# A change to a kernel

A Trainium2 kernel in raw Bass. Each change is traced through the code before it is run; then its result is given, and at the end why.

## The inputs

From the reference program:

~~~python
D_MODEL = 1024
BATCH = 1
SEQ = 512
DEPTH = 1
DEC_BATCH = 8
DEC_SEQ = 4
PAST_LEN = 2048
PAGE_SIZE = 128
HEAD_DIM = 64
RWKV_HEADS = D_MODEL // (2 * HEAD_DIM)
C_A = RWKV_HEADS * HEAD_DIM
R_DECAY = 32
R_ICLR = 32
R_GATE = 96
RW_IN = 3 * C_A + R_DECAY + R_ICLR + R_GATE
NSA_HEADS = D_MODEL // (2 * HEAD_DIM)
NSA_KV_HEADS = 2
NSA_GROUP = NSA_HEADS // NSA_KV_HEADS
C_B = NSA_HEADS * HEAD_DIM
KV_W = 2 * NSA_KV_HEADS * HEAD_DIM
CMP_LEN = 32
CMP_STRIDE = 16
CMP_RATIO = CMP_LEN // CMP_STRIDE
CMP_HIDDEN = HEAD_DIM
SEL_BLOCK = 64
N_SEL = 16
WINDOW = 512
Q_BLOCK = 64
OFF_Q = RW_IN
OFF_KVC = OFF_Q + C_B
OFF_KVS = OFF_KVC + KV_W
OFF_KVW = OFF_KVS + KV_W
OFF_NG = OFF_KVW + KV_W
OFF_MG = OFF_NG + 3 * NSA_HEADS
N_IN = OFF_MG + 2 * D_MODEL
N_GROUPS = 4
EXPERTS_PER_GROUP = 8
N_EXPERTS = N_GROUPS * EXPERTS_PER_GROUP
TOP_K = 2
D_EXPERT = D_MODEL // 2
MOE_BLOCK = 128
RMS_EPS = 1e-6
GN_EPS = 64e-5
NEG_INF = -1e30
FORCE_SCORE = 1e6
F32 = jnp.float32
~~~

The reference program's inputs, by name, type and shape:

~~~text
x_prompt: float32 [1, 512, 1024]
x_sample: float32 [8, 4, 1024]
cache_cmp_kv: float32 [1, 160, 128, 2, 2, 64]
cache_slc_kv: float32 [1, 160, 128, 2, 2, 64]
cache_win_kv: float32 [1, 8, 512, 2, 2, 64]
state_wkv: float32 [1, 8, 8, 64, 64]
state_shift: float32 [1, 8, 1696]
page_table: int32 [8, 16]
norm1: float32 [1, 1024]
w_in: float32 [1, 1024, 5048]
mu_shift: float32 [1, 1696]
w0: float32 [1, 512]
w_decay_up: float32 [1, 32, 512]
a0: float32 [1, 512]
w_iclr_up: float32 [1, 32, 512]
w_gate_up: float32 [1, 96, 512]
k_k: float32 [1, 512]
k_a: float32 [1, 512]
r_k: float32 [1, 8, 64]
ln_x_w: float32 [1, 512]
ln_x_b: float32 [1, 512]
q_norm: float32 [1, 64]
kc_norm: float32 [1, 64]
ks_norm: float32 [1, 64]
kw_norm: float32 [1, 64]
cmp_pe_k: float32 [1, 32, 64]
cmp_w1_k: float32 [1, 32, 64, 64]
cmp_b1_k: float32 [1, 64]
cmp_w2_k: float32 [1, 64, 64]
cmp_pe_v: float32 [1, 32, 64]
cmp_w1_v: float32 [1, 32, 64, 64]
cmp_b1_v: float32 [1, 64]
cmp_w2_v: float32 [1, 64, 64]
w_branch_a: float32 [1, 512, 1024]
w_branch_b: float32 [1, 512, 1024]
w_out: float32 [1, 1024, 1024]
norm2: float32 [1, 1024]
w_route_group: float32 [1, 1024, 4]
b_route_group: float32 [1, 4]
w_route_expert: float32 [1, 1024, 32]
b_route_expert: float32 [1, 32]
w_exp_gate: float32 [1, 32, 1024, 512]
w_exp_up: float32 [1, 32, 1024, 512]
w_exp_down: float32 [1, 32, 512, 1024]
~~~

## The kernel

This version passes the check below. Parts that the changes do not touch are left out, as marked.

~~~python
from contextlib import ExitStack
import concourse.bass as bass
from concourse import mybir
import numpy as np
F32 = mybir.dt.float32
F32R = mybir.dt.float32r
I32 = mybir.dt.int32
U32 = mybir.dt.uint32
ALU = mybir.AluOpType
ACT = mybir.ActivationFunctionType
AX_X = mybir.AxisListType.X
P = 128
D = 1024
KC = D // P
TPR, NB, TS = 512, 8, 4
TSM = NB * TS
T = TPR + TSM
TH = T // 2
HD = 64
RW_IN = 1696
CH = 64
NCH = TPR // CH + 1
TP = NCH * CH
LV = 5
PAGE, NPAGES, PAST = 128, 16, 2048
NKC_P = (TPR - 32) // 16 + 1
# ... lines 27 to 29 left out
NE, CAP = 32, 64
# ... lines 31 to 34 left out
RMS_EPS, GN_EPS = 1e-6, 64e-5
# ... lines 36 to 39 left out
def shape_constants():
# ... lines 41 to 51 left out
    c["eye2"] = (s == t)
    lv = []
    for l in range(1, LV + 1):
        b = 2 ** l
        lv.append((s // (2 * b) == t // (2 * b)) & (s // b % 2 == 0) & (t // b % 2 == 1))
    c["levels"] = np.concatenate(lv, 1)
# ... lines 58 to 64 stand in the diff
    b4, g, m, st = p // 32, p // 16 % 2, p // 4 % 4, p % 4
    nb = np.arange(TSM)
    new = [(nb[None, :] // TS == (4 * h + b4)[:, None]) & (nb[None, :] % TS <= st[:, None]) for h in range(2)]
    c["new_s"] = np.concatenate([np.where(x, 0.0, NEG) for x in new], 1)
    c["win_old"] = np.where(np.arange(TS)[None, :] > st[:, None], 0.0, NEG)
    c["sumheads"] = (b4[:, None] == b4[None, :]) & (g[:, None] == g[None, :]) & (st[:, None] == st[None, :])
    n = np.arange(P)[:, None] * 16
# ... lines 72 to 85 left out
    out, at, cols = {}, 0, []
# ... lines 87 to 92 left out
CONST_AT, CONSTS = shape_constants()
# ... lines 94 to 105 left out
        self.eng, self.sem, self.n = eng, sem, 0
# ... lines 107 to 114 left out
def project_inputs(nc, io, PS, sem, cst, z, scr):
    with ExitStack() as ctx:
        def t(name, shape, dt=F32):
# ... lines 118 to 135 left out
        for s, (kind, width, src) in enumerate(slabs):
# ... lines 137 to 148 left out
        FIRST = 4
# ... lines 150 to 160 left out
        root_in, root_out = sem("p1_root_in"), sem("p1_root_out")
# ... lines 162 to 177 left out
        with nc.Block() as block:
            @block.sync
            def _(sp):
# ... lines 181 to 188 left out
                for s in range(1, len(slabs)):
# ... lines 190 to 194 left out
                    kind, wd, src = slabs[s]
# ... lines 196 to 241 left out
            def _(pe):
                for i, (s, kind, a, m, b) in enumerate(units):
# ... lines 244 to 254 left out
                    if kind == "T":
                        src = xg if k < FIRST else hT
# ... lines 257 to 288 left out
            def _(act):
# ... lines 290 to 294 left out
                def root(k):
                    m, nh, lo = norm_rows(k)
                    act.wait_ge(root_in, k + 2)
                    nc.scalar.activation(ssh[m, 0:nh], ssh[m, 0:nh], ACT.Sqrt).then_inc(root_out, 1)
                act.wait_ge(zeroed, 1)
                for i, (s, kind, a, m, b) in enumerate(units):
# ... lines 301 to 309 left out
                    if a == 4:
                        rows = slice(0, P)
                        if kind == "kvwg":
                            rows = slice(0, 64)
                            nc.scalar.activation(gate[64:96, k % NEV, :], quarter_psum(i)[64:96, 0:24], ACT.Sigmoid).then_inc(gated, 1)
                        nc.scalar.activation(ev[rows, k % NEV, 0:P], quarter_psum(i)[rows], ACT.Copy).then_inc(evac_act, 1)
                    elif kind == "kvwg":
                        nc.scalar.activation(gate[0:m, k % NEV, :], unit_psum(i)[:, 256:280], ACT.Sigmoid).then_inc(gated, 1)
# ... lines 318 to 326 left out
            def _(dve):
# ... lines 328 to 331 left out
                    nc.vector.tensor_scalar(xg[:, c, :], xT[:, c, :], io["P"]("norm1", c), None, ALU.mult).then_inc(xg_ready, 1)
# ... lines 333 to 338 left out
                dve.sem_inc(root_in, 1)
                dve.wait_ge(root_out, 1)
# ... lines 341 to 353 left out
                for i, (s, kind, a, m, b) in enumerate(units):
# ... lines 355 to 371 left out
                    dve.sem_inc(root_in, 1)
                    dve.wait_ge(root_out, k + 2)
# ... lines 374 to 377 left out
def compress_weights(hold):
    def part(at, width):
        return hold[:, at:at + width]
    return (part(0, 4096).rearrange("p (k l f) -> p k l f", k=2, l=32), part(4096, 256).rearrange("p (k n) -> p k n", k=2),
            part(4352, 64).rearrange("p (k l) -> p k l", k=2), part(4416, HD))
def gate_rows(io, u, n=1):
    return io["y2_dram"].rearrange("r n -> (r n)").rearrange("(u p t) -> p u t", p=P, t=T)[:, u:u + n]
def rwkv(nc, io, PS, sem, cst, z, hold, table, scr):
    Pm = io["P"]
    with ExitStack() as ctx:
        def t(name, shape, dt=F32):
            return ctx.enter_context(nc.sbuf_tensor(name, shape, dt))
        zrk = hold[:].rearrange("p (c s) -> p c s", c=8)
        zvl = t("r_zvl", [P, 6, TP])
        r_, k_, v_ = zrk[:, 0:4, :], zrk[:, 4:8, :], zvl[:, 0:4, :]
# ... lines 393 to 395 left out
        sp2 = t("r_sp2", [P, 4, TP])
        lw, a_, L, kk = z[:, 0:4, :], z[:, 4:8, :], z[:, 8:12, :], sp2[:, :, :]
        g_ = t("r_g", [P, 4, TP])
# ... lines 399 to 401 left out
        BD = t("r_BD", [P, 4, TP])
        KD = t("r_KD", [P, 4, TP])
        E3 = t("r_E3", [P, 4, TP])
        tw, sg = E3[0:32, 0, 0:T], E3[0:96, 1, 0:T]
# ... lines 406 to 410 left out
        wc = t("r_wc", [P, 4, NCH - 1 + NB])
# ... lines 412 to 418 left out
        def part(width):
            taken[0] += width
            return scr[:, taken[0] - width:taken[0]]
        tok = [part(768).rearrange("p (k a s) -> p k a s", k=3, a=4),
               spare[:, 0:768].rearrange("p (k a s) -> p k a s", k=3, a=4)]
        spare2 = z[:, 8:14, :].rearrange("p a s -> p (a s)")
        G = [part(1024).rearrange("p (k a b s) -> p k a b s", k=2, a=4, b=2)] + [ap.rearrange("p (k a b s) -> p k a b s", k=2, a=4, b=2)
                                               for ap in (spare[:, 768:1792], spare2[:, 0:1024])]
        TB = [part(512).rearrange("p (a b s) -> p a b s", a=4, b=2)] + [ap.rearrange("p (a b s) -> p a b s", a=4, b=2)
                                              for ap in (spare[:, 1792:2304], spare2[:, 1024:1536])]
        NT = [part(4 * LV * CH).rearrange("p (a l s) -> p a l s", a=4, l=LV),
              spare2[:, 1536:1536 + 4 * LV * CH].rearrange("p (a l s) -> p a l s", a=4, l=LV)]
        X = sp2
        U0 = part(256).rearrange("p (a s) -> p a s", a=4)
        U = part(256).rearrange("p (a s) -> p a s", a=4)
        S = t("r_S", [P, 4, HD])
# ... lines 435 to 442 stand in the diff
        mixed, lora_in, lora_mm = sem("r_mixed"), sem("r_lora_in"), sem("r_lora_mm")
        lora_out, kk2_ready, kk_mm, kk_used = sem("r_lora_out"), sem("r_kk2"), sem("r_kkmm"), sem("r_kkused")
        L_ready, exps, ops_ready, e3_free = sem("r_L"), sem("r_exps"), sem("r_ops"), sem("r_e3free")
        bonus_in, bonus_mm, bonus_out = sem("r_bonus_in"), sem("r_bonus_mm"), sem("r_bonus_out")
        gram, gram_out, tok_out = sem("r_gram"), sem("r_gram_out"), sem("r_tok_out")
        x_mm, x_out = (sem("r_xa_mm"), sem("r_xb_mm")), (sem("r_xa_out"), sem("r_xb_out"))
        t_mm, t_out = (sem("r_ta_mm"), sem("r_tb_mm")), (sem("r_ta_out"), sem("r_tb_out"))
        nt_out = sem("r_nt_out")
        u0_mm, u0_out, u_mm, u_out = sem("r_u0_mm"), sem("r_u0_out"), sem("r_u_mm"), sem("r_u_out")
        y_mm, y_out, s_mm, s_out = sem("r_y_mm"), sem("r_y_out"), sem("r_s_mm"), sem("r_s_out")
        sat_mm, sat_out, exp_out, sf_mm, sf_out = (sem("r_sat_mm"), sem("r_sat_out"), sem("r_exp_out"), sem("r_sf_mm"),
                                                   sem("r_sf_out"))
        gn_ready, back_mm, back_out, oa_ready, out_dma = (sem("r_gn"), sem("r_back_mm"), sem("r_back_out"),
# ... lines 456 to 461 stand in the diff
        norm_ready, norm_mm = sem("r_norm_ready"), sem("r_norm_mm")
        x_zeroed, g1_out = sem("r_x_zeroed"), sem("r_g1_out")
        scanned = sem("r_scanned")
        pchain, mix_done = sem("r_pchain"), sem("r_mix_done")
        dchain, achain, s_init = sem("r_dchain"), sem("r_achain"), sem("r_s_init")
# ... lines 467 to 473 left out
        halves = (slice(0, 64), slice(64, 128))
# ... lines 475 to 478 left out
        psTok = PS[:, 2048:2816].rearrange("p (k a s) -> p k a s", k=3, a=4)
        psS = PS[:, 2816:3072].rearrange("p (a s) -> p a s", a=4)
        psU0 = PS[:, 3072:3328].rearrange("p (a s) -> p a s", a=4)
# ... lines 482 to 487 stand in the diff
        def late(l):
            return int(l >= EARLY)
        def steps(c, l):
            return (LV - EARLY) * c + l - EARLY + 1 if late(l) else EARLY * c + l + 1
# ... lines 492 to 503 left out
        with nc.Block() as block:
            @block.sync
            def _(sp):
# ... lines 507 to 519 left out
                sp.dma_start(S0, io["wkv_in"]).then_inc(s0_in, 16)
# ... lines 521 to 523 left out
                for g in (slice(0, HD), slice(HD, P)):
                    sp.dma_start(w1[g], io["cmp_w1"][g, :, :, g]).then_inc(cw_in, 16)
                sp.dma_start(pe2, io["cmp_pe"]).then_inc(cw_in, 16)
                sp.dma_start(w2, io["cmp_w2"]).then_inc(cw_in, 16)
# ... lines 528 to 540 stand in the diff
                link(eng.tensor_scalar(zm(cs)[:, :, 0:1], z[:, cs, 0:1], -1.0, None, ALU.mult))
                zs = z[:, cs, TPR:T].rearrange("p c (b t) -> p c b t", t=TS)
                zms = zm(cs)[:, :, TPR:T].rearrange("p c (b t) -> p c b t", t=TS)
                for c in range(n):
                    link(eng.tensor_tensor(zms[:, c, :, 1:TS], zs[:, c, :, 0:TS - 1], zs[:, c, :, 1:TS], ALU.subtract))
                link(eng.tensor_tensor(zms[:, :, :, 0], shift[:, cs], zs[:, :, :, 0], ALU.subtract))
            @block.gpsimd
            def _(pool):
                link = Chain(pool, pchain)
                G_ = nc.gpsimd
                pool.wait_ge(mixed, 2)
                link(G_.memset(v_[:, :, T:TP], 0.0))
                for tile in (BK, AR):
                    link(G_.memset(tile[:, :, :, T:TP], 0.0))
                for tile in (BD, KD):
                    link(G_.memset(tile[:, :, T:TP], 0.0))
                link(G_.memset(SAT[:], 0.0))
                link(G_.memset(S[:], 0.0))
                pool.sem_inc(s_init, 1)
                pool.wait_ge(scanned, 1)
                link(G_.tensor_tensor(KD[:, :, 0:T], L[:, :, 0:T], lw[:, :, 0:T], ALU.subtract))
                pool.sem_inc(L_ready, 1)
                for at, end, n in ((0, TPR, CH), (TPR, T, TS)):
                    for c in range(4):
                        l3 = L[:, c, at:end].rearrange("p (c s) -> p c s", s=n)
# ... lines 566 to 571 stand in the diff
                V = nc.vector
                def bc(ap, shape):
                    return ap.to_broadcast(shape)
                link(V.tensor_copy(lastz[:, :, 0:1], z[:, :, TPR - 1:TPR]))
                link(V.tensor_copy(lastz[:, :, 1:1 + NB], z[:, :, TPR + TS - 1:T:TS]))
                dve.sem_inc(last_rows, 1)
                dve.wait_ge(par_in, 16)
                for cs in (slice(12, 14), slice(4, 8), slice(8, 12), slice(0, 4)):
# ... lines 580 to 585 left out
                    if cs.start in (12, 0):
                        dve.sem_inc(mixed, 1)
# ... lines 588 to 593 left out
                dve.sem_inc(root_in, 1)
                dve.wait_ge(lora_out, 12)
# ... lines 596 to 599 left out
                dve.wait_ge(root_out, 1)
# ... lines 601 to 615 left out
                dve.wait_ge(exps, 1)
                link(V.scalar_tensor_tensor(out=AR[:, :, 0, 0:T], in0=kk[:, :, 0:T], scalar=-1.0, in1=KD[:, :, 0:T],
                                            op0=ALU.mult, op1=ALU.mult))
                dve.wait_ge(exps, 2)
                link(V.tensor_tensor(AR[:, :, 1, 0:T], r_[:, :, 0:T], BD[:, :, 0:T], ALU.mult))
                dve.wait_ge(exps, 3)
# ... lines 622 to 624 left out
                dve.wait_ge(exps, 5)
# ... lines 626 to 631 left out
                for c in range(4):
                    dve.wait_ge(bonus_mm, c + 1)
                    link(V.tensor_tensor(a_[:, c, 0:T], wide(c % 2), v_[:, c, 0:T], ALU.mult))
                    dve.sem_inc(bonus_out, 1)
                link(V.memset(X[:, :, 0:LV * CH], 0.0))
                dve.sem_inc(x_zeroed, 1)
                def inverse_masks(c):
# ... lines 639 to 648 left out
                    V.tensor_tensor(tb8, tb8, bc(cst["eye2"].unsqueeze(1), [P, 8, CH]), ALU.add).then_inc(gram_out, 1)
                def value_masks(c):
# ... lines 651 to 653 left out
                    V.tensor_tensor(g[:, 1], psG[:, 1], mG, ALU.mult).then_inc(g1_out, 1)
                    if n > 1:
                        mL = cst["levels"].rearrange("p (l s) -> p l s", l=LV)
                        V.tensor_tensor(NT[c % 2][:, :, 1:n], bc(g[:, 0, :, 0, :].unsqueeze(2), [P, 4, n - 1, CH]),
                                        bc(mL[:, 1:n].unsqueeze(1), [P, 4, n - 1, CH]), ALU.mult).then_inc(nt_out, 1)
                def level(c, l):
                    tb, ps = TB[c % 3], psT[late(l)]
                    dve.wait_ge(t_mm[late(l)], steps(c, l))
# ... lines 662 to 665 left out
                    V.tensor_tensor(o, o, packed(ps[:, :, 1], l), ALU.add).then_inc(t_out[late(l)], 1)
                def center(c):
                    dve.wait_ge(y_out, c + 1)
                    m = st1[:, 4 * c:4 * c + 4]
                    link(V.reduce_sum(m, Yt[:, c], AX_X))
# ... lines 671 to 677 stand in the diff
                        inverse_masks(early)
                    if 0 <= middle < NCH - 1:
                        level(middle, 2)
                    if early < NCH:
# ... lines 682 to 690 left out
                    if 0 <= middle < NCH - 1:
                        level(middle, 3)
                    if c >= 0:
                        center(c)
                    if early < NCH - 1:
# ... lines 696 to 749 stand in the diff
                    act.wait_ge(lora_mm, 3 * c + 1)
                    A(lw[:, c, 0:T], wide(3 * c), ACT.Sigmoid, bias=Pm("w0", c)).then_inc(lora_out, 1)
                    act.wait_ge(lora_mm, 3 * c + 2)
                    A(a_[:, c, 0:T], wide(3 * c + 1), ACT.Sigmoid, bias=Pm("a0", c)).then_inc(lora_out, 1)
                    act.wait_ge(lora_mm, 3 * c + 3)
                    A(g_[:, c, 0:T], wide(3 * c + 2), ACT.Copy).then_inc(lora_out, 1)
                act.wait_ge(root_in, 1)
                A(kka[0:8, 0, 0:T], kka[0:8, 0, 0:T], ACT.Sqrt).then_inc(root_out, 1)
                gate_value(4)
                act.wait_ge(L_ready, 1)
                A(KD[:, :, 0:T], KD[:, :, 0:T], ACT.Exp).then_inc(exps, 1)
                A(BD[:, :, 0:T], L[:, :, 0:T], ACT.Exp).then_inc(exps, 1)
                A(E3[:, :, 0:T], L[:, :, 0:T], ACT.Exp, scale=-1.0).then_inc(exps, 1)
                act.wait_ge(L_ready, 2)
                A(lw[:, :, 0:T], lw[:, :, 0:T], ACT.Exp).then_inc(exps, 1)
                A(wc[:, :, 0:8], L[:, :, CH - 1:TPR:CH], ACT.Exp)
                A(wc[:, :, 8:16], L[:, :, TPR + TS - 1:T:TS], ACT.Exp).then_inc(exps, 1)
                for u in range(5, NGATE):
                    gate_value(u)
                act.wait_ge(ops_ready, 1)
                act.wait_ge(x_zeroed, 1)
                def level(c, l):
# ... lines 772 to 777 stand in the diff
                        act.wait_ge(s_init, 1)
                        act.wait_ge(sat_mm, 1)
                        A(SAT[:, :, :, 0:TSM], psSAT[:, :, :, 0:TSM], ACT.Copy).then_inc(sat_out, 1)
                    if c >= 0:
                        act.wait_ge(u0_mm, c + 1)
                        A(U0[:], psU0, ACT.Copy).then_inc(u0_out, 1)
                    if 0 <= middle < NCH - 1:
                        level(middle, 2)
                    if c >= 0:
                        act.wait_ge(u_mm, c + 1)
# ... lines 788 to 793 stand in the diff
                    if 0 <= middle < NCH - 1:
                        level(middle, 3)
                    if early < NCH - 1:
                        level(early, 1)
# ... lines 798 to 807 stand in the diff
                def gates(u):
                    if u >= 2:
                        pe.wait_ge(wgate_in[u % 2], 16 * (u // 2))
                        pe.wait_ge(gate_out, u - 1)
# ... lines 812 to 819 left out
                pe.wait_ge(lora_in, 1)
                for c in range(4):
                    cs = slice(c * P, (c + 1) * P)
                    for j, (lhsT, rhs) in enumerate(((wup[0:32, cs], tw), (wup[32:64, cs], zvl[32:64, 4, 0:T]),
# ... lines 824 to 827 left out
                        if u >= 4:
                            pe.wait_ge(lora_out, u - 3)
                        mmT(u, P, lhsT, rhs).then_inc(lora_mm, 1)
                pe.wait_ge(lora_out, 9)
# ... lines 832 to 836 left out
                pe.wait_ge(lora_out, 12)
# ... lines 838 to 849 left out
                for c in range(4):
                    if c >= 2:
                        pe.wait_ge(bonus_out, c - 1)
                    mmT(c % 2, P, cst["blockones"], kka[:, c, 0:T]).then_inc(bonus_mm, 1)
                pe.wait_ge(bonus_out, 4)
# ... lines 855 to 857 left out
                def grams(c):
                    ts = slice(c * CH, (c + 1) * CH)
                    if c == NCH - 1:
                        pe.wait_ge(s0_in, 16)
                        pe.wait_ge(g1_out, c)
# ... lines 863 to 868 left out
                        last.then_inc(sat_mm, 1)
                        pe.wait_ge(sat_out, 1)
                    if c:
                        pe.wait_ge(g1_out, c)
# ... lines 873 to 876 left out
                    if c:
                        pe.wait_ge(t_out[0], steps(c - 1, 1))
                    for pr in range(4):
                        for h in halves:
                            last = M(psN[h, pr], AR[h, pr, 0, ts], BK[h, pr, 0, ts], start=True, stop=True)
                    last.then_inc(gram, 1)
# ... lines 883 to 894 stand in the diff
                        pe.wait_ge(gram_out, c + 1)
                    else:
                        pe.wait_ge(t_out[late(l - 1)], steps(c, l - 1))
                        pe.wait_ge(nt_out, c + 1)
                    if l == EARLY and c:
                        pe.wait_ge(t_out[1], steps(c - 1, LV - 1))
# ... lines 901 to 905 left out
                def level_t(c, l):
                    pe.wait_ge(x_out[late(l)], steps(c, l))
                    ps = psT[late(l)]
# ... lines 909 to 917 left out
                def solve_right(c):
                    g, tk, ts = G[c % 3], tok[c % 2], slice(c * CH, (c + 1) * CH)
                    pe.wait_ge(tok_out, c + 1)
                    pe.wait_ge(g1_out, c + 1)
                    if c:
                        pe.wait_ge(s_out, min(c, NCH - 1))
                    for pr in range(4):
# ... lines 925 to 929 left out
                        for h in halves:
                            last = M(psU0[h, pr], g[h, 1, pr, 0], tk[h, 0, pr], start=False, stop=True)
                    last.then_inc(u0_mm, 1)
                def solve(c):
                    l = last_step(c)
                    pe.wait_ge(t_out[late(l)], steps(c, l))
# ... lines 936 to 943 stand in the diff
                    if c:
                        pe.wait_ge(y_out, c)
                    for pr in range(4):
                        for h in halves:
# ... lines 948 to 956 left out
                def state(c):
                    tk = tok[c % 2]
                    for pr in range(4):
                        for h in halves:
                            M(psS[h, pr], tk[h, 1, pr], U[h, pr], start=True, stop=False)
                        for h in halves:
                            last = M(psS[h, pr], tk[h, 2, pr], tk[h, 0, pr], start=False, stop=True)
                    last.then_inc(s_mm, 1)
                for c in range(-2, NCH):
                    early, middle = c + 2, c + 1
                    inverse = 0 <= middle < NCH - 1
                    if early < NCH:
# ... lines 969 to 980 stand in the diff
                        level_x(early, 0)
                    if c >= 0:
                        outputs(c)
                    if inverse:
                        level_x(middle, 3)
                    if early < NCH:
# ... lines 987 to 992 stand in the diff
                        level_x(early, 1)
                    if 0 <= middle < NCH:
                        token_major(middle, 1)
                    if inverse:
# ... lines 997 to 1024 stand in the diff
            pages = [eng.value_load(table[0:1, bass.ds(4 * i + ((4 * half + b) * NPAGES + j), 1)], min_val=0,
                                    max_val=pool.shape[0] - 1) for j in range(4)]
            for j, page in enumerate(pages):
                src = pool[bass.ds(page, 1)].rearrange("a p k t -> p (a k) t")
                eng.dma_start(dst(b, 4 * i + j), src).then_inc(arrived, 16)
def compress(nc, io, PS, sem, cst, hold, table, kcT_p, vc_p, kcT_s, vc_s):
    with ExitStack() as ctx:
        def t(name, shape, dt=F32):
# ... lines 1033 to 1036 left out
        cols = t("c_cols", [P, 2, 32, NKC_P + 1])
# ... lines 1038 to 1046 left out
        arrived, arrived_pool = ([sem(f"c_arrived{q}{b}") for b in range(NB)] for q in ("", "_pool"))
# ... lines 1048 to 1050 left out
        kc_mm, kc_out, root_in, root_out = sem("c_kc_mm"), sem("c_kc_out"), sem("c_root_in"), sem("c_root_out")
# ... lines 1052 to 1057 left out
        def hidden_ps(r, g):
            at = (2048 if r % 2 == 0 else 0) + 512 * g
# ... lines 1060 to 1064 left out
        def load_sequence(eng, b, first, count, landed):
# ... lines 1066 to 1068 left out
            with eng.Fori(0, 2) as i:
                pages = [eng.value_load(table[0:1, bass.ds(n * i + (b * NPAGES + first + j), 1)], min_val=0,
                                        max_val=io["cmp_pool"].shape[0] - 1) for j in range(n)]
                for j, page in enumerate(pages):
                    src = io["cmp_pool"][bass.ds(page, 1)].rearrange("a p k t -> p (a k) t")
                    dst = raw[:, b % NRAW, bass.ds(n * i + (first + j), 1)].rearrange("p a k t -> p (a k) t")
                    eng.dma_start(dst, src).then_inc(landed[b], 16)
        with nc.Block() as block:
            @block.sync
            def _(sp):
                sp.dma_start(rows[:], io["kvc"][0:TPR, :].rearrange("(i p) n -> p i n", p=P)).then_inc(rows_in, 16)
# ... lines 1080 to 1145 left out
            def _(act):
# ... lines 1147 to 1149 left out
                for kv in range(2):
                    for a in range(2):
                        src = PS[:, 512 * kv + 16 * a:512 * kv + 16 * (a + NKC_P)].rearrange("p (n l) -> p l n", l=16)
# ... lines 1153 to 1161 left out
                def root(r):
                    n = 2 * sequences(r)
                    act.wait_ge(root_in, r + 1)
                    A(ss[0:length(r), 0:n], ss[0:length(r), 0:n], ACT.Sqrt).then_inc(root_out, 1)
# ... lines 1166 to 1180 left out
            def _(dve):
# ... lines 1182 to 1193 left out
                def normalise(r):
                    nk, nb = length(r), sequences(r)
                    dve.wait_ge(kc_mm, r + 1)
                    if r:
                        dve.wait_ge(kT_mm, r)
                    ps = kc_ps(r)[0:nk, 0:nb * 256].rearrange("p (b k n) -> p b k n", b=nb, k=2)
                    link(V.tensor_copy(kraw[0:nk, 0:nb], ps))
                    dve.sem_inc(kc_out, 1)
                    k = kraw[0:nk, 0:nb, 0, :].rearrange("p b (g d) -> p b g d", g=2)
                    q = ksq[0:nk, 0:nb].rearrange("p b (g d) -> p b g d", g=2)
                    s = ss[0:nk, 0:2 * nb]
                    s3 = s.rearrange("p (b g) -> p b g", g=2)
                    link(V.tensor_tensor(q, k, k, ALU.mult))
                    link(V.reduce_sum(s3, q, AX_X))
                    link(V.tensor_scalar(s, s, 1.0 / HD, RMS_EPS, ALU.mult, ALU.add))
                    dve.sem_inc(root_in, 1)
                    dve.wait_ge(root_out, r + 1)
                    link(V.reciprocal(s, s))
                    link(V.tensor_tensor(k, k, s3.unsqueeze(3).to_broadcast([nk, nb, 2, HD]), ALU.mult))
                    gb = gain[0:nk].unsqueeze(1).unsqueeze(1).to_broadcast([nk, nb, 2, HD])
                    link(V.tensor_tensor(k, k, gb, ALU.mult))
                    if r == 0:
                        for a in range(2):
                            link(V.tensor_copy(kdup[0:nk, :, a, :], k[:, 0]))
                        link(V.tensor_copy(vc_p[0:nk, :], kraw[0:nk, 0, 1, :]))
                    else:
                        link(V.tensor_copy(vc_s[0:nk, 2 * r - 2:2 * r, :], kraw[0:nk, :, 1, :]))
                    dve.sem_inc(normed, 1)
# ... lines 1222 to 1233 left out
                    link(V.tensor_tensor(bias[half[kv], 0:1], hidden_ps(0, 0)[half[kv], NKC_P:NKC_P + 1], io["P"](name)[half[kv]],
                                         ALU.add))
# ... lines 1236 to 1248 left out
def prompt_attention(nc, io, PS, sem, cst, kcT_p, vc_p, table, kv, wkv):
    with ExitStack() as ctx:
        def t(name, shape, dt=F32):
# ... lines 1252 to 1286 left out
        with nc.Block() as block:
# ... lines 1288 to 1315 left out
            def _(pe):
                M, X = nc.tensor.matmul, nc.tensor.transpose
# ... lines 1318 to 1506 left out
    def t(name, shape, dt=F32):
# ... lines 1508 to 1514 left out
def attend_and_merge(nc, block, io, PS, sem, cst, kcT_s, vc_s, table, kv_first, wkv, sa, wk, x1, first, big, second, xe,
                     slots, toks, late, w_in, routed):
    with ExitStack() as ctx:
        def t(name, shape, dt=F32, c=ctx):
# ... lines 1519 to 1522 left out
        X = expert_set(big)
# ... lines 1524 to 1529 left out
        sg = t("m_sg", [P, 2, 2, TH])
# ... lines 1531 to 1551 left out
        sq_out, root_in, root_out, rstd_ready = sem("m_sq_out"), sem("m_root_in"), sem("m_root_out"), sem("m_rstd_ready")
# ... lines 1553 to 1574 left out
        o_mm, o_out, back_mm, back_out = sem("s_o_mm"), sem("s_o_out"), sem("s_back_mm"), sem("s_back_out")
# ... lines 1576 to 1578 left out
        GATEC, PCC, IMPC, SUMC, BACK = (3072, 3264), (3072, 3328), (3200, 3456), (3264, 3504), (3328, 3968)
# ... lines 1580 to 1663 left out
        def _(pe):
            M, X = nc.tensor.matmul, nc.tensor.transpose
# ... lines 1666 to 1711 left out
            def turn_rows(hf):
                pe.wait_ge(e_out, hf + 1)
                k = 0
                for rnd, n in enumerate(turns[hf]):
                    at = rounds_before[hf] + rnd
# ... lines 1717 to 1719 left out
                    for j in range(n):
                        if rnd == len(turns[hf]) - 1:
                            src, w = ((Es, PAST), (Ew, 512))[j]
                            last = X(PS[0:TSM, o + j * P:o + j * P + P], src[:, w:w + TSM], cst["ident"])
                        else:
                            src = Es[:, k * P:k * P + P] if k < 16 else Ew[:, (k - 16) * P:(k - 15) * P]
# ... lines 1726 to 1773 left out
            for c in range(4):
                if c >= 2:
                    pe.wait_ge(score_out, c - 1)
                at = 2560 - 512 * (c % 2)
# ... lines 1778 to 1877 left out
        def _(act):
# ... lines 1879 to 1897 left out
            for c in range(4):
                act.wait_ge(score_mm, c + 1)
                at = 2560 - 512 * (c % 2)
# ... lines 1901 to 1925 left out
            def root(p):
                act.wait_ge(root_in, p + 1)
                A(ss[:, p:p + 1], ss[:, p:p + 1], ACT.Sqrt).then_inc(root_out, 1)
# ... lines 1929 to 1952 left out
        def _(dve):
# ... lines 1954 to 2039 left out
            def rows_back(hf):
                dve.wait_ge(back_mm, hf + 1)
                src = PS[0:HD, BACK[hf]:BACK[hf] + P].rearrange("p (b c a t) -> p a c b t", b=4, c=4, a=2)
# ... lines 2043 to 2089 left out
                    V.tensor_tensor(wr[:], wr[:], io["P"]("norm2", 0, KC).unsqueeze(2).to_broadcast([P, KC, 36]),
                                    ALU.mult).then_inc(wr_ready, 1)
# ... lines 2092 to 2181 left out
    src = io[("w_exp_gate", "w_exp_up", "w_exp_down")[m]]
    return src[bass.ds(e, 1)].rearrange("a (p c) n -> p (a c n)", p=P)
def experts(nc, block, io, PS, sem, cst, wk, x1, first, big, second, xe_all, slots, toks, ids, late, w_in, routed):
    with ExitStack() as ctx:
        def t(name, shape, dt=F32):
# ... lines 2187 to 2202 left out
        y_out, idx_ready, paced, pe_paced = sem("e_y_out"), sem("e_idx_ready"), sem("e_paced"), sem("e_pe_paced")
        exp_out, oh_ready, sum_mm, hot_ready, table_mm, tables = (sem("e_exp_out"), sem("e_oh_ready"), sem("e_sum_mm"),
                                                                  sem("e_hot_ready"), sem("e_table_mm"), sem("e_tables"))
# ... lines 2206 to 2209 left out
        def part(*shape, dt=F32):
            n = int(np.prod(shape))
            taken[0] += n
            ap = scratch[:, taken[0] - n:taken[0]]
            names = " ".join("abc"[:len(shape)])
            ap = ap if dt == F32 else ap.bitcast(dt)
            return ap.rearrange(f"p ({names}) -> p {names}", **dict(zip("abc", shape)))
# ... lines 2217 to 2227 left out
        LAST = NE - 6
        rows = [min(P, T - i * P) for i in range(5)]
        top, low = slice(0, CAP), slice(CAP, 2 * CAP)
        psX = PS[:, 0:512].rearrange("p (c t) -> p c t", c=KC)
        psG, psU = PS[top, 512:1024], PS[low, 1024:1536]
# ... lines 2233 to 2308 left out
        def _(pe):
            M, X = nc.tensor.matmul, nc.tensor.transpose
# ... lines 2311 to 2510 left out
def build(nc, io):
    with ExitStack() as ctx:
        def stage(run, *args):
            own = []
            def sem(name):
                own.append(nc.alloc_semaphore(name))
                return own[-1]
# ... lines 2518 to 2520 left out
        PS = ctx.enter_context(nc.psum_tensor("PS", [P, 4096], F32))
        cst_t = ctx.enter_context(nc.sbuf_tensor("cst", [P, NCST], F32))
        par = ctx.enter_context(nc.sbuf_tensor("par", [P, NPAR], F32))
# ... lines 2524 to 2529 left out
        cst = Consts()
        io["par_sb"] = par
        io["P"] = lambda name, c=0, n=1: par[:, PAR_AT[name][0] + c:PAR_AT[name][0] + c + n]
        with ExitStack() as c2:
# ... lines 2534 to 2543 left out
            kv = c2.enter_context(nc.sbuf_tensor("kv", [P, 4, NPAGES, 2, PAGE], F32))
# ... lines 2545 to 2579 left out
    arrays, io = {}, {}
# ... lines 2581 to 2583 left out
        io[name] = nc.dram_tensor("in_" + name, a.shape, mybir.dt.from_np(a.dtype), kind="ExternalInput").ap()
    def take(name, shape):
        io[name] = nc.dram_tensor("out_" + name, shape, F32, kind="ExternalOutput").ap()
    def scratch(name, shape, dt=F32):
        io[name] = nc.dram_tensor("scratch_" + name, shape, dt, kind="Internal").ap()
# ... lines 2589 to 2648 left out
    (cp, cs), (sp, ss), (wp, ws) = rows(o["kvc"]), rows(o["kvs"]), rows(o["kvw"])
# ... lines 2650 to 2652 left out
    wkv_s = o["wkv_s"].reshape(2, HD, 4, NB, HD).transpose(3, 2, 0, 4, 1).reshape(1, NB, 8, HD, HD)
    return (o["y"][0:TPR].reshape(1, TPR, D), o["y"][TPR:].reshape(NB, TS, D), cp, sp, wp, wkv_p, sh[None, 0:1],
            cs, ss, o["win_s"].reshape(1, NB, 512, 2, 2, HD), wkv_s, sh[None, 1:])
~~~

## The check

Each version is built for the chip and then run in the instruction-level simulator with its race detector on. The run must end, and the outputs must be finite and agree with the reference within bounds. A version can fail by a data race, a semaphore race, a deadlock, NaN or inf, wrong values, a read of memory that it has not written, or a refusal by the build. The simulator fills memory that was never written with NaN and refuses most reads of bytes that still belong to an earlier tile.

## Change 1, to the kernel above

~~~diff
--- before.py
+++ after.py
@@ -58,7 +58,7 @@
     tok = np.arange(T)
     start = np.where(tok < TPR, tok % CH == 0, tok % TS == 0)
     c["restart"] = np.repeat((~start)[None, :], P, 0)
-    c["seq"] = ((p % CH)[:, None] // TS == np.arange(NB)[None, :])
+    c["seq"] = ((p % TSM)[:, None] // TS == np.arange(NB)[None, :])
     q = np.arange(4)[None, :, None] * P + p[:, None, None]
     c["cmpneg_p"] = np.where(np.arange(NKC_P)[None, None, :] * 16 + 31 <= q, 0.0, NEG).reshape(P, -1)
     c["cmp_p"] = (np.arange(NKC_P)[None, None, :] * 16 + 31 <= q).reshape(P, -1)
@@ -435,8 +435,9 @@
         Yt = part(NCH * 256).rearrange("p (c a i) -> p c a i", c=NCH, a=4)
         S0 = E3[:, :, 0:512].rearrange("p a (b i) -> p a b i", b=NB)
         SAT = t("r_SAT", [P, 4, 2, CH])
-        expd = [part(1024).rearrange("p (k b i) -> p k b i", k=2, b=NB),
-                sp2[:].rearrange("p a s -> p (a s)")[:, 0:1024].rearrange("p (k b i) -> p k b i", k=2, b=NB)]
+        pairs = [part(1024).rearrange("p (k b i) -> p k b i", k=2, b=NB),
+                 sp2[:].rearrange("p a s -> p (a s)")[:, 0:1024].rearrange("p (k b i) -> p k b i", k=2, b=NB)]
+        expd = [pairs[pr // 2][:, pr % 2] for pr in range(4)]
         ysq = part(256).rearrange("p (a i) -> p a i", a=4)
         st1, st2 = t("r_st1", [P, NCH * 4]), t("r_st2", [P, NCH * 4])
         par_in, lora_w, s0_in = sem("r_par_in"), sem("r_lora_w"), sem("r_s0_in")
@@ -456,6 +457,8 @@
                                                           sem("r_oa"), sem("r_out_dma"))
         shift_dma = sem("r_shift_dma")
         root_in, root_out = sem("r_root_in"), sem("r_root_out")
+        rs_ready, gn_pool = sem("r_rs_ready"), sem("r_gn_pool")
+        oa_terms, s0_decayed = sem("r_oa_terms"), sem("r_s0_decayed")
         lastz = t("r_lastz", [P, 14, 1 + NB])
         last_rows = sem("r_last_rows")
         tok_mm = sem("r_tok_mm")
@@ -482,6 +485,10 @@
         psU = PS[:, 3328:3584].rearrange("p (a s) -> p a s", a=4)
         psY = PS[:, 3584:3840].rearrange("p (a s) -> p a s", a=4)
         psSAT = PS[:, 0:512].rearrange("p (a b s) -> p a b s", a=4, b=2)
+        LAST = NCH - 1
+        psBack = PS[:, 0:2048].rearrange("p (a s) -> p a s", a=4)
+        psBackS = PS[:, 0:256].rearrange("p (a s) -> p a s", a=4)
+        psF = [PS[:, 2048 + 512 * pr:2560 + 512 * pr] for pr in range(4)]
         def levels(c):
             return LV if c < NCH - 1 else 1
         EARLY = 2
@@ -528,13 +535,17 @@
                 sp.dma_start(gain, io["kc_gain"]).then_inc(cw_in, 16)
                 sp.wait_ge(s_out, NCH - 1)
                 sp.dma_start(io["wkv_p"], S[:]).then_inc(out_dma, 16)
-                sp.wait_ge(sf_out, 4)
-                sp.dma_start(io["wkv_s"], S0).then_inc(out_dma, 16)
-                sp.wait_ge(oa_ready, 4)
-                sp.dma_start(io["oa_dram"], BD[:, :, 0:T]).then_inc(out_dma, 16)
+                sp.wait_ge(oa_ready, 2)
+                sp.dma_start(io["oa_dram"][:, :, 0:TPR], BD[:, :, 0:TPR]).then_inc(out_dma, 16)
+                for pr in range(4):
+                    sp.wait_ge(sf_out, pr + 1)
+                    sp.dma_start(io["wkv_s"][:, pr], S0[:, pr]).then_inc(out_dma, 16)
+                    if pr == 2:
+                        sp.wait_ge(oa_ready, 3)
+                        sp.dma_start(io["oa_dram"][:, :, TPR:T], BD[:, :, TPR:T]).then_inc(out_dma, 16)
                 sp.wait_ge(shift_dma, 16)
                 sp.wait_ge(cw_in, 96)
-                sp.wait_ge(out_dma, 48)
+                sp.wait_ge(out_dma, 16 * 7)
             def shift_rows(eng, link, cs):
                 n = cs.stop - cs.start
                 link(eng.tensor_tensor(zm(cs)[:, :, 1:TPR], z[:, cs, 0:TPR - 1], z[:, cs, 1:TPR], ALU.subtract))
@@ -566,6 +577,22 @@
                         link(G_.tensor_tensor(lw[:, c, at:end].rearrange("p (c s) -> p c s", s=n),
                                               l3[:, :, n - 1:n].to_broadcast([P, (end - at) // n, n]), l3, ALU.subtract))
                 pool.sem_inc(L_ready, 1)
+                pool.wait_ge(bonus_out, 4)
+                pool.wait_ge(lora_out, 12)
+                for c in range(4):
+                    link(G_.tensor_scalar(a_[:, c, 0:T], a_[:, c, 0:T], Pm("ln_b", c), None, ALU.add))
+                    link(G_.tensor_tensor(a_[:, c, 0:T], a_[:, c, 0:T], g_[:, c, 0:T], ALU.mult))
+                    link(G_.tensor_scalar(g_[:, c, 0:T], g_[:, c, 0:T], Pm("ln_w", c), None, ALU.mult))
+                pool.sem_inc(oa_terms, 1)
+                for c in range(LAST - 1):
+                    if c == LAST - 2:
+                        pool.wait_ge(sat_mm, 1)
+                        pool.wait_ge(exps, 5)
+                        link(G_.tensor_tensor(S0, S0, wc[:, :, 8:16].unsqueeze(3).to_broadcast([P, 4, NB, HD]), ALU.mult))
+                        pool.sem_inc(s0_decayed, 1)
+                    pool.wait_ge(rs_ready, c + 1)
+                    G_.tensor_tensor(Yt[:, c], Yt[:, c], st2[:, 4 * c:4 * c + 4].unsqueeze(2).to_broadcast([P, 4, HD]),
+                                     ALU.mult).then_inc(gn_pool, 1)
             @block.vector
             def _(dve):
                 link = Chain(dve, dchain)
@@ -671,7 +698,20 @@
                     link(V.tensor_scalar(m, m, 1.0 / HD, None, ALU.mult))
                     link(V.tensor_tensor(Yt[:, c], Yt[:, c], bc(m.unsqueeze(2), [P, 4, HD]), ALU.subtract))
                     link(V.tensor_tensor(ysq[:], Yt[:, c], Yt[:, c], ALU.mult))
-                    link(V.reduce_sum(st2[:, 4 * c:4 * c + 4], ysq[:], AX_X))
+                    d = st2[:, 4 * c:4 * c + 4]
+                    link(V.reduce_sum(d, ysq[:], AX_X))
+                    link(V.tensor_scalar(d, d, 1.0 / HD, GN_EPS, ALU.mult, ALU.add))
+                    dve.sem_inc(root_in, 1)
+                def inverse_root(c):
+                    d = st2[:, 4 * c:4 * c + 4]
+                    dve.wait_ge(root_out, c + 2)
+                    link(V.reciprocal(d, d))
+                def normalise(c):
+                    link(V.tensor_tensor(Yt[:, c], Yt[:, c], bc(st2[:, 4 * c:4 * c + 4].unsqueeze(2), [P, 4, HD]), ALU.mult))
+                    dve.sem_inc(gn_ready, 1)
+                def finish(cols, ps):
+                    link(V.tensor_tensor(BD[:, :, cols], ps, g_[:, :, cols], ALU.mult))
+                    V.tensor_tensor(BD[:, :, cols], BD[:, :, cols], a_[:, :, cols], ALU.add).then_inc(oa_ready, 1)
                 for c in range(-2, NCH - 1):
                     early, middle = c + 2, c + 1
                     if early < NCH:
@@ -696,54 +736,49 @@
                         level(early, 1)
                     if 0 <= middle < NCH - 1:
                         level(middle, 4)
+                    if c >= 1:
+                        inverse_root(c - 1)
+                        dve.sem_inc(rs_ready, 1)
                     if c >= 0:
                         dve.wait_ge(s_out, c + 1)
+                dve.wait_ge(oa_terms, 1)
+                dve.wait_ge(tok_mm, 3 * NCH - 1)
+                dve.wait_ge(back_mm, 4)
+                finish(slice(0, 256), psBack[:, :, 0:256])
                 dve.wait_ge(u_out, NCH)
                 seq = bc(cst["seq"].unsqueeze(2), [P, NB, HD])
-                def spread(pr):
-                    e = expd[pr % 2]
-                    if pr >= 2:
-                        dve.wait_ge(sf_mm, pr - 1)
-                    V.tensor_tensor(e[:, 0], bc(U[:, pr, :].unsqueeze(1), [P, NB, HD]), seq, ALU.mult)
-                    link(V.tensor_tensor(e[:, 1], bc(tok[(NCH - 1) % 2][:, 0, pr, :].unsqueeze(1), [P, NB, HD]), seq, ALU.mult))
-                    dve.sem_inc(exp_out, 1)
-                spread(0)
-                link(V.tensor_tensor(S0, S0, bc(wc[:, :, 8:16].unsqueeze(3), [P, 4, NB, HD]), ALU.mult))
                 for pr in range(4):
-                    if pr < 3:
-                        spread(pr + 1)
+                    V.tensor_tensor(expd[pr], bc(U[:, pr, :].unsqueeze(1), [P, NB, HD]), seq, ALU.mult).then_inc(exp_out, 1)
+                inverse_root(LAST - 1)
+                normalise(LAST - 1)
+                center(LAST)
+                dve.wait_ge(back_mm, 8)
+                finish(slice(256, TPR), psBack[:, :, 256:TPR])
+                inverse_root(LAST)
+                normalise(LAST)
+                dve.wait_ge(s0_decayed, 1)
+                for pr in range(4):
                     dve.wait_ge(sf_mm, pr + 1)
-                    V.tensor_tensor(S0[:, pr], S0[:, pr], PS[:, 512 * (pr % 2):512 * (pr % 2) + 512].rearrange(
-                        "p (b i) -> p b i", b=NB), ALU.add).then_inc(sf_out, 1)
-                center(NCH - 1)
-                Yf = Yt[:].rearrange("p c a i -> p (c a) i")
-                link(V.tensor_scalar(st2[:], st2[:], 1.0 / HD, GN_EPS, ALU.mult, ALU.add))
-                dve.sem_inc(root_in, 1)
-                dve.wait_ge(root_out, 2)
-                link(V.reciprocal(st2[:], st2[:]))
-                link(V.tensor_tensor(Yf, Yf, bc(st2[:].unsqueeze(2), [P, NCH * 4, HD]), ALU.mult))
-                dve.sem_inc(gn_ready, 1)
-                for pr in range(4):
-                    dve.wait_ge(back_mm, pr + 1)
-                    link(V.tensor_scalar(BD[:, pr, 0:T], PS[:, pr * 1024:pr * 1024 + T], Pm("ln_w", pr), Pm("ln_b", pr),
-                                         ALU.mult, ALU.add))
-                    link(V.tensor_tensor(BD[:, pr, 0:T], BD[:, pr, 0:T], a_[:, pr, 0:T], ALU.add))
-                    V.tensor_tensor(BD[:, pr, 0:T], BD[:, pr, 0:T], g_[:, pr, 0:T], ALU.mult).then_inc(oa_ready, 1)
+                    V.tensor_tensor(S0[:, pr], S0[:, pr], psF[pr].rearrange("p (b i) -> p b i", b=NB), ALU.add).then_inc(sf_out, 1)
+                    if pr == 2:
+                        dve.wait_ge(back_mm, 9)
+                        finish(slice(TPR, T), psBackS[:, :, 0:TSM])
             @block.scalar
             def _(act):
                 link = Chain(act, achain)
                 A = nc.scalar.activation
-                act.wait_ge(mixed, 1)
-                link(A(tw, zvl[0:32, 4, 0:T], ACT.Tanh))
-                link(A(sg, zvl[0:96, 5, 0:T], ACT.Sigmoid))
-                act.sem_inc(lora_in, 1)
                 def gate_value(u):
                     if u:
                         act.wait_ge(gate_in, u)
                     if u >= 2:
                         act.wait_ge(gate_st[u % 2], 16 * (u // 2))
                     A(two(gate[:, u % 2]), gate_ps(u), ACT.Sigmoid).then_inc(gate_out, 1)
-                for u in range(4):
+                gate_value(0)
+                act.wait_ge(mixed, 1)
+                link(A(tw, zvl[0:32, 4, 0:T], ACT.Tanh))
+                link(A(sg, zvl[0:96, 5, 0:T], ACT.Sigmoid))
+                act.sem_inc(lora_in, 1)
+                for u in range(1, 4):
                     gate_value(u)
                 act.wait_ge(mixed, 2)
                 for c in range(4):
@@ -772,6 +807,10 @@
                     k = late(l)
                     act.wait_ge(x_mm[k], steps(c, l))
                     A(parity(X[:, :, xl(l)], l, 0), packed(psX[k], l), ACT.Copy).then_inc(x_out[k], 1)
+                def root(c):
+                    d = st2[:, 4 * c:4 * c + 4]
+                    act.wait_ge(root_in, c + 2)
+                    A(d, d, ACT.Sqrt).then_inc(root_out, 1)
                 for c in range(-2, NCH):
                     early, middle = c + 2, c + 1
                     if early == NCH - 1:
@@ -788,6 +827,8 @@
                         A(U[:], psU, ACT.Copy).then_inc(u_out, 1)
                     if early < NCH:
                         level(early, 0)
+                    if c >= 1:
+                        root(c - 1)
                     if c >= 0:
                         act.wait_ge(y_mm, c + 1)
                         A(Yt[:, c], psY, ACT.Copy).then_inc(y_out, 1)
@@ -798,10 +839,9 @@
                     if 0 <= middle < NCH - 1:
                         level(middle, 4)
                     if 0 <= middle < NCH:
-                        act.wait_ge(tok_mm, 3 * (middle + 1))
+                        act.wait_ge(tok_mm, 3 * (middle + 1) - int(middle == LAST))
                         A(tok[middle % 2], psTok, ACT.Copy).then_inc(tok_out, 1)
-                act.wait_ge(root_in, 2)
-                A(st2[:], st2[:], ACT.Sqrt).then_inc(root_out, 1)
+                root(LAST)
             @block.tensor
             def _(pe):
                 M = nc.tensor.matmul
@@ -883,12 +923,16 @@
                 def token_major(c, k3):
                     if c:
                         pe.wait_ge(tok_out, c)
-                    if k3 == 2 and c >= 1:
+                    if c >= 1 and k3 == (1 if c == LAST else 2):
                         pe.wait_ge(s_out, c)
                     for pr in range(4):
                         for h in halves:
-                            last = M(psTok[h, k3, pr], (v_, BD, KD)[k3][h, pr, c * CH:(c + 1) * CH],
-                                     cst["eye2"][h, :], start=True, stop=True)
+                            if c == LAST and k3 == 1:
+                                for at, src in ((h.start, BD), (h.start + TSM, KD)):
+                                    last = M(psTok[at:at + TSM, 1, pr], src[h, pr, TPR:T], cst["eye2"][h, :], start=True, stop=True)
+                            else:
+                                last = M(psTok[h, k3, pr], (v_, BD, KD)[k3][h, pr, c * CH:(c + 1) * CH],
+                                         cst["eye2"][h, :], start=True, stop=True)
                     last.then_inc(tok_mm, 1)
                 def level_x(c, l):
                     if l == 0:
@@ -936,8 +980,18 @@
                     pe.wait_ge(u0_out, c + 1)
                     for pr in range(4):
                         for h in halves:
-                            last = M(psU[h, pr], TB[c % 3][h, pr, 1], U0[h, pr], start=True, stop=True)
+                            last = M(psU[h, pr], TB[c % 3][h, pr, 1], U0[h, pr], start=True, stop=(c < LAST))
+                        if c == LAST:
+                            for h in halves:
+                                low = slice(h.start + TSM, h.start + 2 * TSM)
+                                last = M(psU[low, pr], v_[h, pr, TPR:T], cst["eye2"][h, :], start=False, stop=True)
                     last.then_inc(u_mm, 1)
+                def back(c):
+                    for pr in range(4):
+                        for h in halves:
+                            out = psBackS[h, pr] if c == LAST else psBack[h, pr, c * CH:(c + 1) * CH]
+                            last = M(out, Yt[h, c, pr], cst["eye2"][h, :], start=True, stop=True)
+                    last.then_inc(back_mm, 1)
                 def outputs(c):
                     g, tk, ts = G[c % 3], tok[c % 2], slice(c * CH, (c + 1) * CH)
                     pe.wait_ge(u_out, c + 1)
@@ -969,12 +1023,26 @@
                         grams(early)
                     if c >= 0:
                         solve_right(c)
+                    if c == LAST:
+                        pe.wait_ge(gn_pool, 5)
+                        back(4)
                     if inverse:
                         level_x(middle, 2)
                     if 0 <= middle < NCH:
                         token_major(middle, 0)
                     if c >= 0:
                         solve(c)
+                    if c == LAST - 1:
+                        pe.wait_ge(g1_out, NCH)
+                        pe.wait_ge(gram_out, NCH)
+                        pe.wait_ge(t_out[0], steps(LAST, 0))
+                        pe.wait_ge(t_out[1], steps(LAST - 1, LV - 1))
+                        pe.wait_ge(gn_pool, 2)
+                        back(0)
+                        back(1)
+                    if c == LAST:
+                        pe.wait_ge(gn_pool, 6)
+                        back(5)
                     if inverse:
                         level_t(middle, 2)
                     if early < NCH:
@@ -987,6 +1055,10 @@
                         level_t(early, 0)
                     if 0 <= c < NCH - 1:
                         state(c)
+                    if c == LAST - 1:
+                        pe.wait_ge(gn_pool, 4)
+                        back(2)
+                        back(3)
                     if inverse:
                         level_t(middle, 3)
                     if early < NCH - 1:
@@ -997,28 +1069,27 @@
                         level_x(middle, 4)
                     if early < NCH - 1:
                         level_t(early, 1)
-                    if 0 <= middle < NCH:
+                    if 0 <= middle < LAST:
                         token_major(middle, 2)
                     if inverse:
                         level_t(middle, 4)
-                tk = tok[(NCH - 1) % 2]
-                for pr in range(4):
+                def final_state(pr):
                     pe.wait_ge(exp_out, pr + 1)
-                    if pr >= 2:
-                        pe.wait_ge(sf_out, pr - 1)
                     for h in halves:
-                        o = 512 * (pr % 2)
-                        M(PS[h, o:o + 512], tk[h, 1, pr], expd[pr % 2][h, 0], start=True, stop=False)
-                        last = M(PS[h, o:o + 512], tk[h, 2, pr], expd[pr % 2][h, 1], start=False, stop=True)
+                        last = M(psF[pr][h], tok[LAST % 2][h, 1, pr], expd[pr][h], start=True, stop=True)
                     last.then_inc(sf_mm, 1)
+                pe.wait_ge(gn_pool, 7)
+                back(6)
+                final_state(0)
                 pe.wait_ge(gn_ready, 1)
-                pe.wait_ge(sf_out, 4)
-                for pr in range(4):
-                    for c in range(NCH):
-                        for h in halves:
-                            o = pr * 1024 + c * CH
-                            last = M(PS[h, o:o + CH], Yt[h, c, pr], cst["eye2"][h, :], start=True, stop=True)
-                    last.then_inc(back_mm, 1)
+                back(7)
+                for pr in range(1, 3):
+                    final_state(pr)
+                pe.wait_ge(y_out, NCH)
+                final_state(3)
+                pe.wait_ge(gn_ready, 2)
+                pe.wait_ge(oa_ready, 1)
+                back(LAST)
 def load_pages(eng, table, dst, pool, half, arrived, seqs=range(4), groups=(0, NPAGES // 4)):
     for b in seqs:
         with eng.Fori(*groups) as i:
~~~

### Trace

1. Hunks in diff order.
   - `seq` uses `p % TSM`.
   - `expd` becomes four [P,8,64] tiles over the same two 1024-column areas.
   - New semaphores are `rs_ready`, `gn_pool`, `oa_terms`, `s0_decayed`.
   - New PSUM views are `psBack` (banks 0 to 3), `psBackS` (bank 0, columns 0:256) and `psF` (banks 4 to 7).
   - SP splits the output DMAs.
   - GpSimd gains the a_/g_ terms, the S0 decay and the Yt scaling.
   - DVE gets per-chunk roots and `finish`.
   - ACT moves `gate_value(0)` and gains `root(c)`.
   - PE packs BD and KD for the last chunk, adds v into psU, and interleaves `back(c)` and `final_state`.

2. Packed last chunk. NCH = 9, LAST = 8, TSM = 32. `token_major(8,1)` writes `psTok[at:at+TSM,1,pr]` at partitions 0, 32, 64, 96, with K = 64 and M = 32. The Trainium skill's TensorE page allows output starts at 0/32/64/96. BD lands in rows 0:32 and KD in rows 32:64 of each half. `solve(8)` adds `v_` transposed onto rows 32:64 with `start=False`. Does a later start clear the partial sums? For each pair both halves start first, then both accumulate, and the next pair starts only after that. The pair's sums are complete by then. Padded source tokens of BK are zero, so `outputs(8)` should gain nothing from the v rows. `seq` with `p % 32` matches both blocks. Values agree with B·u + K·v.

3. `tok_mm` count: eight chunks give 24, and chunk 8 adds two, making 26. ACT waits `3*9 - 1` = 26 and DVE waits `3 * NCH - 1` = 26. Slot k=2 of psTok keeps chunk 7's finite data. Its bank 5 is shared with psS, so the ACT read of it must follow the DVE read of psS. The `s_out` 8 wait, moved to k3 == 1, gives that order.

4. Root counts. `root_in` is 1 before the loop, and `center(c)` makes it c+2. ACT `root(c)` waits c+2 and makes `root_out` c+2. `inverse_root(c)` waits c+2. First trip: center(0) gives 2, root(0) runs in ACT iteration 1, and inverse_root(0) in DVE iteration 1. Last: center(8) gives 10 and the trailing `root(LAST)` waits 10. No cycle appears.

5. GpSimd. `rs_ready` reaches 7 at DVE c = 7. The Pool loop covers c = 0..6, so `gn_pool` reaches 7, and back(6) waits 7. The S0 decay waits `sat_mm` 1, which follows PE's `s0_in` 16, and `exps` 5 for wc. S0 is therefore loaded and already read. All Pool operands are SBUF. a_ is free after `bonus_out` 4 and g_ is complete at `lora_out` 12. DVE reads both only after `oa_terms`.

6. Deadlock check of the tail. DVE waits `back_mm` 4, which needs `gn_pool` 4 from DVE c = 4. DVE then waits `u_out` 9; PE's solve(8) follows back(4), which needs `gn_pool` 5. back(7) needs `gn_ready` 1, set before center(8). `back_mm` 8 follows back(7). back(8) needs `gn_ready` 2, which needs root(8). DVE does not wait `back_mm` 9 until its third S0 pair, and `sf_mm` 4 does not depend on that pair. The chain ends. SP's 16 * 7 covers one wkv_p, two oa and four wkv_s transfers.

7. psF banks. Bank 4 (psTok) is free because solve_right(8) waits `tok_out` 9. Bank 5 (psS) has `s_out` 8. Bank 6 (psU0, psU) has `u0_out` and `u_out` 9. Bank 7 (psY) has the added `pe.wait_ge(y_out, NCH)` before final_state(3). These are ordered at bank granularity.

8. expd storage. expd[2] and expd[3] overlay X. DVE writes them after `u_out` 9, which follows every level matmul. expd[0] and expd[1] lie in another 1024 columns, outside X. BD columns are overwritten only after `tok_mm` 26, and the DMA of 0:TPR does not meet the later write of TPR:T.

9. First back writes. At c = 7 PE waits `g1_out` 9, `gram_out` 9, `t_out[0]` = 17 and `t_out[1]` = 24, which retires the DVE reads of banks 0 to 3. ACT's level reads retired through the `x_out` waits of level_t. back(0) and back(1) then write columns 0:128 of each bank, and back(2) and back(3) write columns 128:256.

10. First DVE read of psBack. After `dve.wait_ge(back_mm, 4)`, `finish(slice(0, 256), psBack[:, :, 0:256])` reads columns 0:256 of banks 0, 1, 2 and 3 on all partitions. What keeps PE out of those banks meanwhile? PE at c = 8 runs solve_right(8), whose waits are `tok_out` 9, `g1_out` 9 and `s_out` 8. It then does `pe.wait_ge(gn_pool, 5); back(4)`. back(4) writes columns 256:320 of the same four banks. `gn_pool` 5 rests on `rs_ready` 5, from DVE c = 5, long before finish. None of these waits follows the finish read.

11. Could another edge close it? PE's `oa_ready` 1 wait stands only before back(LAST). Solve(8) waits `t_out` 17 and `u0_out` 9, neither after finish. back(5) waits `gn_pool` 6 and back(6) waits 7, so they are open as well. The first PE wait whose signal comes after finish on DVE's queue is exp_out 1, waited in final_state(0) after back(6). Three back groups are unordered against the read. In time they should meet: `tok_mm` 26 releases DVE and, through ACT's psTok copy, PE. The finish read covers 1024 fp32 elements per partition, about a microsecond, beside a short solve_right(8).

12. Byte ranges are disjoint (0:256 against 256:448). The Trainium skill's PSUM page says a TensorE write and a VectorE access to one bank and quadrant collide even at different columns, and that the guard must be by bank. The surrounding code guards by bank too, as in step 7 and with `s_out` before psTok k=2.

13. Later reads. finish(256:512) waits `back_mm` 8, and PE's next write to bank 0 is back(8) after `gn_ready` 2, which follows that read. This one closes.

14. `gate_value(0)` now runs before `mixed` 1. It waits for nothing when u = 0, as before, so its PSUM input does not depend on `mixed`. Whether its `gate` tile overlays bytes used by the mixing lies in omitted lines, so it is left open.

15. Weighing. Counts, values and memory ownership hold in the printed lines, with no cycle. The one fault found is back(4), back(5) and back(6) writing banks 0 to 3 while DVE's first finish reads them, with no semaphore between. The forecast is a PSUM bank conflict. The doubt is whether the detector counts disjoint columns of a bank.

Verdict before the run: it fails with a data race (chance of passing: 36 in 100).

### Result

The version failed with a data race.

~~~text
PsumBankConflict: PSUM bank conflict (core 0): DVE READ(PS) and the earlier PE WRITE(PS) both use PSUM bank 0, partitions 0-31, and nothing orders them: the earlier instruction is PE instruction #2627 and engine DVE is only synchronized with PE instructions through #2610.
Prior Instruction I-4576 :  PE Matmult wait:S[r_gn_pool]>=5 out=[dt.float32@PS_set+256:[[4096, 64], [1, 64]]] in=[dt.float32@cst_set+1339:[[3034, 64], [1, 64]], dt.float32@scr_set+5120:[[7680, 64], [1, 64]]] start_tensor_calc=True stop_tensor_calc=True tile_size=(64, 64) tile_position=(0, 0) 
Current Instruction I-1785 : DVE TensorTensor wait:S[r_back_mm]>=4 out=[dt.float32@r_BD_set:[[2304, 128], [576, 4], [1, 256]]] in=[dt.float32@PS_set:[[4096, 128], [512, 4], [1, 256]], dt.float32@r_g_set:[[2304, 128], [576, 4], [1, 256]]] op=AluOpType.mult  update:S[r_dchain]++1
~~~

## Why change 1 failed

Another version passed the same check. Against the failing version (the hunks that bear on the fault; one other is left out):

~~~diff
--- before.py
+++ after.py
@@ -486,7 +486,7 @@
         psY = PS[:, 3584:3840].rearrange("p (a s) -> p a s", a=4)
         psSAT = PS[:, 0:512].rearrange("p (a b s) -> p a b s", a=4, b=2)
         LAST = NCH - 1
-        psBack = PS[:, 0:2048].rearrange("p (a s) -> p a s", a=4)
+        psBack = PS[:, 0:2048].rearrange("p (j a s) -> p a j s", j=4, a=4)
         psBackS = PS[:, 0:256].rearrange("p (a s) -> p a s", a=4)
         psF = [PS[:, 2048 + 512 * pr:2560 + 512 * pr] for pr in range(4)]
         def levels(c):
@@ -710,7 +711,10 @@
                     link(V.tensor_tensor(Yt[:, c], Yt[:, c], bc(st2[:, 4 * c:4 * c + 4].unsqueeze(2), [P, 4, HD]), ALU.mult))
                     dve.sem_inc(gn_ready, 1)
                 def finish(cols, ps):
-                    link(V.tensor_tensor(BD[:, :, cols], ps, g_[:, :, cols], ALU.mult))
+                    o, g = BD[:, :, cols], g_[:, :, cols]
+                    if len(ps.shape) == 4:
+                        o, g = (ap.rearrange("p a (j s) -> p a j s", s=2 * CH) for ap in (o, g))
+                    link(V.tensor_tensor(o, ps, g, ALU.mult))
                     V.tensor_tensor(BD[:, :, cols], BD[:, :, cols], a_[:, :, cols], ALU.add).then_inc(oa_ready, 1)
                 for c in range(-2, NCH - 1):
                     early, middle = c + 2, c + 1
@@ -744,7 +748,7 @@
                 dve.wait_ge(oa_terms, 1)
                 dve.wait_ge(tok_mm, 3 * NCH - 1)
                 dve.wait_ge(back_mm, 4)
-                finish(slice(0, 256), psBack[:, :, 0:256])
+                finish(slice(0, 256), psBack[:, :, 0:2])
                 dve.wait_ge(u_out, NCH)
                 seq = bc(cst["seq"].unsqueeze(2), [P, NB, HD])
                 for pr in range(4):
@@ -753,7 +757,7 @@
                 normalise(LAST - 1)
                 center(LAST)
                 dve.wait_ge(back_mm, 8)
-                finish(slice(256, TPR), psBack[:, :, 256:TPR])
+                finish(slice(256, TPR), psBack[:, :, 2:4])
                 inverse_root(LAST)
                 normalise(LAST)
                 dve.wait_ge(s0_decayed, 1)
@@ -980,16 +984,12 @@
                     pe.wait_ge(u0_out, c + 1)
                     for pr in range(4):
                         for h in halves:
-                            last = M(psU[h, pr], TB[c % 3][h, pr, 1], U0[h, pr], start=True, stop=(c < LAST))
-                        if c == LAST:
-                            for h in halves:
-                                low = slice(h.start + TSM, h.start + 2 * TSM)
-                                last = M(psU[low, pr], v_[h, pr, TPR:T], cst["eye2"][h, :], start=False, stop=True)
+                            last = M(psU[h, pr], TB[c % 3][h, pr, 1], U0[h, pr], start=True, stop=True)
                     last.then_inc(u_mm, 1)
                 def back(c):
                     for pr in range(4):
                         for h in halves:
-                            out = psBackS[h, pr] if c == LAST else psBack[h, pr, c * CH:(c + 1) * CH]
+                            out = psBackS[h, pr] if c == LAST else psBack[h, pr, c // 2, c % 2 * CH:c % 2 * CH + CH]
                             last = M(out, Yt[h, c, pr], cst["eye2"][h, :], start=True, stop=True)
                     last.then_inc(back_mm, 1)
                 def outputs(c):
~~~

The message pairs the first matmul of `back(4)` (I-4576, wait `r_gn_pool`>=5, output from PS column 256) with the first multiply of `finish(slice(0, 256), psBack[:, :, 0:256])` (I-1785).

With `psBack = PS[:, 0:2048].rearrange("p (a s) -> p a s", a=4)` each pair owns one bank, and the chunks run along it. The read takes columns 0:256 of banks 0 to 3. `back(4)`, `back(5)` and `back(6)` write columns 256:448 of the same banks. They wait only for `gn_pool` 5, 6 and 7, fed by `rs_ready` signals that DVE sends before `finish`. `oa_ready` 1 is awaited only before `back(LAST)`.

The rule, from the message and the Trainium skill's PSUM page, is that two engines may not touch one bank and quadrant unordered, even at disjoint columns.

The repair lays PSUM out as `(j a s)`: bank j holds chunks 2j and 2j+1 of all four pairs. The first `finish` reads banks 0 and 1, while `back(4)` to `back(6)` write banks 2 and 3. This cures the conflict without a new wait. `back(LAST)` returns to bank 0 after `oa_ready` 1.

On a chip the same overlap raises `PSUM_COLLISION` and corrupts the read; the page measured TensorE writes against VectorE reads at disjoint columns. The version was not run there.

The trace in hindsight. Step 10 decided it, with steps 11 and 12 closing the other edges and applying the bank rule; the message names exactly `back(4)` and the first `finish`. Recounted: `tok_mm` 24 + 2 = 26, `t_out` 17 and 24, `root_in` 10, 7 output DMAs, 4 × 256 = 1024 elements read. The doubt in step 15, whether disjoint columns count, is settled: they do. Step 2's "should gain nothing from the v rows" rested on left-out lines of `outputs`. The passing version drops that psU accumulation, and the printed hunks do not show where v enters instead, so its pass does not confirm that part. Step 14's open point on `gate_value(0)` drew no objection in the passing version, which keeps the move.

To carry over. When a PSUM evacuation is split so that one engine reads early columns while TensorE still fills later ones, map both to banks and quadrants and look for a wait from that read to the next write into each bank.
